# A change to a kernel

A Trainium2 kernel in raw Bass. Each change is traced through the code before it is run; then its result is given, and at the end why.

## The inputs

From the reference program:

~~~python
D_MODEL = 1024
BATCH = 1
SEQ = 256
DEPTH = 1
HEAD_DIM = 64
NSA_HEADS = 8
NSA_KV_HEADS = 2
NSA_GROUP = NSA_HEADS // NSA_KV_HEADS
SB_HEADS = 8
CMP_BLOCK = 32
CMP_STRIDE = 16
CMP_HIDDEN = HEAD_DIM
SEL_BLOCK = 64
SEL_TOPK = 16
WINDOW = 512
NSA_QBLOCK = 64
SB_QBLOCK = 128
N_BUCKETS = 32
MAX_DISTANCE = 128
D_FF = 4 * D_MODEL
EPS = 1e-6
FORCED_BONUS = 1e4
NEG_BLOCK = -1e9
NEG_LOGIT = -1e30
Q_A_W = NSA_HEADS * HEAD_DIM
KV_A_W = NSA_KV_HEADS * HEAD_DIM
GATE_A_W = NSA_HEADS * 3
SB_W = SB_HEADS * HEAD_DIM
IN_SPLITS = (Q_A_W, KV_A_W, KV_A_W, KV_A_W, KV_A_W, KV_A_W, KV_A_W, GATE_A_W, SB_W, SB_W, SB_W, D_MODEL, D_MODEL)
IN_WIDTH = Q_A_W + 6 * KV_A_W + GATE_A_W + 3 * SB_W + 2 * D_MODEL
MEM_LEN = 256
CHUNK = 128
SG_GROUPS = 8
SG_GROUP_DIM = 64
SG_WIDTH = SG_GROUPS * SG_GROUP_DIM
MLA_HEADS = 8
MLA_NOPE = 64
MLA_ROPE = 32
MLA_V = 64
MLA_QK = MLA_NOPE + MLA_ROPE
MLA_Q_RANK = 384
MLA_KV_RANK = 256
MLA_WIDTH = MLA_HEADS * MLA_V
MEM_HEADS = 4
COL_U = 0
def setup_inputs(seed=0):
    out = dict(first_inputs(seed))
    for name, value in second_inputs(seed + 1).items():
        if name != "x":
            out[name + "_2"] = value
    return out
def setup_inputs(seed=0):
    import zlib
    import numpy as np
    out = dict(_drawn_inputs(seed))
    spreads = {}
    factors = {'rel_bias': 3.27,
     'norm1_g': 8.0,
     'norm2_g': 5.325,
     'cmp_k_w1': 3.374,
     'cmp_k_w2': 3.211,
     'q_norm_g': 8.0,
     'k_norm_g': 8.0,
     'ffn1_norm_2': 2.901,
     'mix_norm_2': 2.846,
     'b_gate_2': 21.573,
     'sg_ln_g_2': 39.058,
     'sg_ln_b_2': 64.0,
     'mla_cq_norm_2': 8.0,
     'mla_ckv_norm_2': 8.0,
     'mla_q_norm_2': 8.0,
     'mla_k_norm_2': 8.0,
     'mem_norm_2': 8.0,
     'mem_q_norm_2': 8.0,
     'mem_k_norm_2': 8.0,
     'ffn2_norm_2': 10.623,
     'sg_b_2': 6.536}
    for name, (base, spread) in spreads.items():
        noise = np.random.default_rng([zlib.crc32(name.encode()), seed]).standard_normal(out[name].shape)
        drawn = base * np.exp(spread * noise) if base else spread * noise
        out[name] = __import__('jax').numpy.asarray(drawn.astype(out[name].dtype))
    for name, factor in factors.items():
        out[name] = (out[name] * factor).astype(out[name].dtype)
    return out
~~~

## The kernel

This version passes the check below. Parts that the changes do not touch are left out, as marked.

~~~python
from contextlib import ExitStack
import numpy as np
import concourse.bass as bass
from concourse import mybir
F32 = mybir.dt.float32
F32R = mybir.dt.float32r
I32 = mybir.dt.int32
ACT = mybir.ActivationFunctionType
ALU = mybir.AluOpType
AX = mybir.AxisListType
P = 128
T = 256
TT = T // P
D = 1024
KD = D // P
HD = 64
# ... lines 17 to 20 left out
N_CMP = 15
# ... lines 22 to 29 left out
C_BEFORE = ((0, 1, 2), (3, 4), (5, 6), (7,))
SPATIAL_AT = {2: (0,), 3: (1,), 4: (2,), 5: (3,), 6: (4,), 7: (5,), 8: (6, 7)}
SQ = 3
RING = 6
# ... lines 34 to 41 stand in the diff
               "qb0": 6, "qb1": 6, "qb2": 7, "qb3": 7}
BEFORE_FIRST = {"x_ss": 0, "bias": 1}
FIRST_SLOTS = 16
BIG = 12582912.0
# ... lines 46 to 53 left out
def span(first, n=P):
    return list(range(first, first + n))
def rot(cols):
    half = len(cols) // 2
    return cols[half:] + cols[:half]
def mla_q_cols(h):
    nope, rope = span(h * 96, 64), span(h * 96 + 64, 32)
    pe = rope + rot(rope)
    return nope + pe if h % 2 == 0 else pe + nope
def stream_chunks():
    out = []
    def stationary(name, cols, rows):
        for r in rows:
            out.append((name, r, cols))
    def moving(name, first, n, k):
        for kk in range(k):
            for j in range(n // P):
                out.append((name, span(kk * P), span(first + j * P)))
    full = [span(k * P) for k in range(KD)]
    half = [span(k * P) for k in range(4)]
    for k in range(KD):
        for c in (C_VS, C_VW, *(C_VB + j * P for j in range(4)), C_KC, C_VC):
            out.append(("w_in", span(k * P), span(c)))
        for c in (C_KB, C_QB):
            for b in range(4):
                out.append(("w_in", span(k * P), span(c + b * P)))
    stationary("w_in", span(C_GA), full)
    for c in (C_KS, C_KW):
        stationary("w_in", span(c), full)
    for b in range(4):
        stationary("w_in", span(b * HD, HD) + span((4 + b) * HD, HD), full)
    for name in ("cmp_k_w1", "cmp_v_w1"):
        for j in range(CMP_CHUNKS):
            out.append((name, j, None))
    for c in (C_MA, C_MB):
# ... lines 89 to 96 stand in the diff
        stationary("w_out", span(m * P), full)
    moving("mem_w_kv_2", 512, 512, KD)
    for m in range(KF):
        stationary("mlp_w1", span(m * P), full)
    for m in range(KD):
        stationary("mlp_w2", span(m * P), [span(k * P) for k in range(KF)])
    def swiglu(gu, down):
        for m in range(KF2):
            stationary(gu, span(m * P), full)
            stationary(gu, span(DFF2 + m * P), full)
        for m in range(KD):
            stationary(down, span(m * P), [span(k * P) for k in range(KF2)])
    swiglu("ffn1_w_gu_2", "ffn1_w_down_2")
    for b in range(3):
        stationary("w_in_2", span(D_CQ + b * P), full)
    for b in range(2):
        stationary("w_in_2", span(D_CKV + b * P), full)
    stationary("w_in_2", 4 * span(D_KR, 32), full)
    for b in range(4):
        stationary("w_in_2", span(D_QM + b * P), full)
    moving("w_in_2", D_V, 512, KD)
    for h in range(8):
        stationary("mla_w_uq_2", mla_q_cols(h), [span(k * P) for k in range(3)])
    for b in range(RAW_GATES):
        stationary("mla_w_ukv_2", span(2 * b * P, HD) + span((2 * b + 1) * P, HD), [span(0), span(P)])
        stationary("w_in_2", span(D_GATE + b * P), full)
    for k in range(2):
        for j in range(4):
            out.append(("mla_w_ukv_2", span(k * P), span(2 * j * P + HD, HD) + span((2 * j + 1) * P + HD, HD)))
    for b in range(4):
        stationary("w_in_2", span(D_U + b * P), full)
    for b in range(RAW_GATES, 24):
        stationary("w_in_2", span(D_GATE + b * P), full)
    for name in ("w_branch_a_2", "w_branch_b_2"):
        for m in range(KD):
            stationary(name, span(m * P), half)
    for k in range(KD // 2):
        for m in C_BEFORE[k]:
            stationary("w_branch_c_2", span(m * P), half)
        for m in range(MIX_EARLY):
            out.append(("w_out_2", full[k], span(m * P)))
    for m in range(KD):
        stationary("w_out_2", span(m * P), full[KD // 2:] if m < MIX_EARLY else full)
# ... lines 140 to 155 left out
MAT = {n: i for i, n in enumerate(MATRICES)}
def shape_constants():
# ... lines 158 to 171 left out
    window, block = k % (N_CMP + 3), q % N_CMP
    m[MAT["spread"]] = (((window == block) | (window == N_CMP + 1)) & (k // (N_CMP + 3) == q // N_CMP)
                        & (k < CMP_ROWS) & (q < 2 * N_CMP))
# ... lines 175 to 195 left out
def plan_psum():
    where, used = {}, [0] * 8
    for name, b in [*BEFORE_FIRST.items(), *FIRST_BANKS.items()]:
        where[name] = (b, used[b])
        used[b] += 1
    def turn(names, banks):
        for n, name in enumerate(names):
# ... lines 203 to 212 left out
    for m, b in enumerate(MIX_BANKS):
        where[f"mix2_{m}"] = (b, used[b])
        used[b] += 1
    return where
def proj_names():
    out = ["ga", "ks", "kw", "qa0", "qa2", "qa3"]
    out += ["cmp_hid_k", "cmp_hid_v", "ma0", "cmp_turn_k", "cmp_turn_v"]
# ... lines 220 to 227 stand in the diff
    out += [f"w2_{m}" for m in range(KD)]
    def swiglu(p):
        return [f"{p}{w}{m}" for m in range(KF2) for w in "gu"] + [f"{p}d{m}" for m in range(KD)]
# ... lines 231 to 239 left out
    return out
def attn_names():
    out = [f"ss_{n}" for n in ("ks", "kw", "qa0", "qa1", "qa2", "qa3")]
# ... lines 243 to 249 stand in the diff
def later_attn_names():
    out = []
    for b in range(4):
# ... lines 253 to 259 left out
    for i in range(12):
        if i < 11:
            out += [f"mla{i + 1}" if i < 7 else f"mem{i - 7}"]
        out += [f"mlat{i}" if i < 8 else f"memt{i - 8}"]
# ... lines 264 to 270 stand in the diff
    return out
ROW_X, ROW_MEM, ROW_1, ROW_2, ROW_3, ROW_4 = range(6)
def build(nc, stream, ada, c_d, x_t, mem_t, cols_d, mats_d, buckets_d, table_d, pos_d, cmp_w2_d,
# ... lines 274 to 276 left out
    with ExitStack() as ctx:
        def sb(name, shape, dt=F32):
# ... lines 279 to 293 left out
        def flat(t):
            return t.rearrange("p a b -> p (a b)")
# ... lines 296 to 299 left out
        ada_ring = sb("ada_ring", [P, ADA_RING, D])
# ... lines 301 to 309 left out
        body = sb_split("body", [P, 64, T])
        shared, wide = body[:, 0:32, :], body[:, 32:64, :]
# ... lines 312 to 315 left out
        bias = shared[:, 16:24, :]
        attn_a, attn_b = shared[:, 24:28, :], shared[:, 28:32, :]
        attn_c = bias[:, 0:4, :]
        k_squares = bias[:, 4:8, :]
        mem_hi, mem_lo = shared[:, 4:12, :], bias
        attn_a_lo1, attn_b_lo1 = pair_k[:, 0:4, :], pair_q[:, 4:8, :]
        attn_a_lo2, attn_c_lo2 = pair_q[:, 0:4, :], bias[:, 4:8, :]
        cmp_sb = attn_a[0:CMP_ROWS, 0, :].rearrange("p (w c) -> p w c", w=2)
        cmp_w2 = attn_a[:, 1, :].rearrange("p (w c) -> p w c", w=2)
        gates, merged = wide[:, 0:24, :], wide[:, 24:32, :]
        merged_lo1, merged_lo2 = wide[:, 16:24, :], pair_k
        mem_n, mem_squares, mem_n_lo = wide[:, 0:8, :], wide[:, 8:16, :], wide[:, 24:32, :]
# ... lines 328 to 336 left out
        attn_b_lo2 = flat(kcat[:, :, :])[:, 0:1024].rearrange("p (b t) -> p b t", t=T)
# ... lines 338 to 342 left out
        bias_cmp = sb("bias_cmp", [P, 8, TT, N_CMP])
        lines = sb("lines", [P, 1024])
        buckets, bias_line, sg_b = lines[0:33, 0:512], lines[0:8, 512:1024], lines[0:1, :]
        vcmp = lines[:, 0:256].rearrange("p (s c) -> p s c", s=2)
        table = sb("table", [33, 8])
        gate_tanh = sb("gate_tanh", [P, TT, 24])
# ... lines 349 to 354 stand in the diff
        kr = ada_flat[:, 1280:1792].rearrange("p (b t) -> p b t", t=T)
        pos = ada_flat[:, 1792:2048]
        sg_v = flat4(vcat[:, :, :, :, :])[:, 0:1024].rearrange("p (t c) -> p t c", t=TT)
        stats = sb("stats", [P, 2, 4, 6])
# ... lines 359 to 369 left out
        spare = [ada_ring[:, i, :] for i in range(ADA_RING)]
        spare += [flat(bias[:, 0:4, :]), flat(bias[:, 4:8, :]), flat(attn_b), flat(qa[:, :, :]), flat(mem_v[:, :, :])]
        spare += [flat(pair_q[:, 4 * i:4 * i + 4, :]) for i in range(2)]
# ... lines 373 to 377 left out
        ada_full = [sem(f"ada_full{i}") for i in range(ADA_RING)]
# ... lines 379 to 382 left out
        loaded = {n: sem(f"loaded_{n}") for n in ("c", "x", "x_end", "mem", "mem_end", "mem_back", "cols", "mats", "bias_in", "small", "pos", "sg", "bias")}
# ... lines 384 to 397 left out
        sb_log_ready, softplus_ready, sb_logits_ready = sem("sb_log_ready"), sem("softplus_ready"), sem("sb_logits_ready")
        logits_ready, weights_raw, weights_ready = sem("logits_ready"), sem("weights_raw"), sem("weights_ready")
# ... lines 400 to 420 left out
        def evacuated(eng, name):
            b, k = where[name]
            eng.wait_ge(bank_free[b], k + 1)
# ... lines 424 to 440 left out
        def splitter(split):
            at = {"next": 0}
            def ahead(name, reach=HALVES):
                while at["next"] < len(split_slots) and split_slots[at["next"]] < slot_at[name] + reach:
                    split(at["next"], split_slots[at["next"]])
                    at["next"] += 1
# ... lines 447 to 470 left out
        def _(sp):
# ... lines 472 to 481 left out
            for half, name in ((slice(0, 4), "x"), (slice(4, 8), "x_end")):
                sp.dma_start(x[:, half, :], x_t[:, half, :]).then_inc(loaded[name], 16)
# ... lines 484 to 491 left out
            for k in range(RING // 2, KD):
# ... lines 493 to 497 left out
                if k == KD // 2:
                    for half, name in ((slice(0, 4), "mem"), (slice(4, 8), "mem_end")):
                        sp.dma_start(mem_n[:, half, :], mem_t[:, half, :]).then_inc(loaded[name], 16)
# ... lines 501 to 520 left out
        def _(pe):
            at = {"chunk": 0, "owed": 0, "squares": 0}
# ... lines 523 to 554 left out
            def project(name, k, rhs, ready=None):
                ps = claim(name)
                hi, lo = rhs
                for i in range(k):
                    chunk = at["chunk"]
                    w_hi, w_lo = take()
                    if ready:
                        ready(i)
                    give_back(mm(ps[:, 0:T], w_hi, R(hi[:, i, :]), i == 0), chunk)
                    mm(ps[:, 0:T], w_hi, R(lo[:, i, :]))
                    ins = mm(ps[:, 0:T], w_lo, R(hi[:, i, :]), stop=i == k - 1)
                done(ins, name)
# ... lines 567 to 641 left out
            u_parts, hidden_parts, mem_parts = (u, u_lo), (hidden, hidden_lo), (mem_hi, mem_lo)
# ... lines 643 to 721 left out
            def cmp_turn():
                for w, n in enumerate("kv"):
                    evacuated(pe, f"cmp_hid_{n}")
                    ps = claim(f"cmp_turn_{n}")
                    done(mm(ps[:, 0:2 * N_CMP], cmp_sb[:, w, :], mats[0:CMP_ROWS, MAT["spread"], 0:2 * N_CMP],
                            True, True), f"cmp_turn_{n}")
                evacuated(pe, "ga")
# ... lines 729 to 732 left out
            def cmp_out():
                evacuated(pe, "cmp_turn_k")
                ps = claim("cmp_out_k")
                done(mm(ps[:, 0:N_CMP], cmp_w2[:, 0, :], cmp_turned[:, 0, 0:N_CMP], True, True), "cmp_out_k")
                evacuated(pe, "cmp_turn_v")
                ps = claim("cmp_out_v")
                done(mm(ps[0:N_CMP, 0:P], cmp_turned[:, 1, 0:N_CMP], cmp_w2[:, 1, :], True, True), "cmp_out_v")
            def cmp_sum():
                evacuated(pe, "cmp_out_k")
                done(mm(claim("ss_cmp")[:, 0:N_CMP], mat("halves"), cmp_k[:, 1, 0:N_CMP], True, True), "ss_cmp")
            def sb_scores(b):
                evacuated(pe, f"kb{b}")
                evacuated(pe, f"qb{b}")
                heads = [(2 * b + s, own, claim(f"sbz{2 * b + s}")) for s, own in enumerate((LO, HI))]
# ... lines 747 to 762 left out
            def pair_values(b, name, weights):
                ps = claim(name)
                for s, own in enumerate((LO, HI)):
                    mm(ps[own, 0:T], pair_v[:, 0, 2 * b + s, own], weights(s)[:, 0:T], True)
                for s, own in enumerate((LO, HI)):
                    ins = mm(ps[own, P:T], pair_v[:, 1, 2 * b + s, own], weights(s)[:, T:T + P], stop=True)
                done(ins, name)
            def sb_values(b):
                for s in range(2):
                    evacuated(pe, f"sbz{2 * b + s}")
                pair_values(b, f"sbo{b}", lambda s: sbw[:, s, 3, :])
            def nsa_scores(b):
                heads = [(2 * b + s, qa[own, b, 0:P], qa[own, b, P:T], kcat[own, s, :]) for s, own in enumerate((LO, HI))]
                def both_tiles(k, at):
                    k = k[:, at:at + P]
                    return bass.AP(k.tensor, k.offset, [k.ap[0], [272, 2], [1, P]])
                for c in "ba":
                    for i, *_ in heads:
                        claim(f"nsa{i}{c}")
                for i, q0, q1, k in heads:
                    mm(bank(f"nsa{i}b")[:, 0:T], q1, both_tiles(k, 0), True)
                for i, q0, q1, k in heads:
                    done(mm(bank(f"nsa{i}b")[:, T:2 * T], q1, both_tiles(k, P), stop=True), f"nsa{i}b")
                for i, q0, q1, k in heads:
                    mm(bank(f"nsa{i}a")[:, 0:272], q0, k[:, 0:272], True)
                for i, q0, q1, k in heads:
                    done(mm(bank(f"nsa{i}a")[:, 272:288], q1, k[:, T:272], stop=True), f"nsa{i}a")
            def turn_block(ps, at_col, src):
# ... lines 791 to 797 stand in the diff
                    ps = bank(f"nsat{i}{c}")
                    late = T + br * T
                    turn_block(ps, 0, w[:, br * P:(br + 1) * P])
                    turn_block(ps, P, w[:, late:late + P])
                    done(turn_block(ps, T, w[:, late + P:late + T]), f"nsat{i}{c}")
            def nsa_values(b):
                name = f"nsao{b}"
                ps = claim(name)
                for br, c in enumerate("sw"):
                    for s in range(2):
                        evacuated(pe, f"nsat{2 * b + s}{c}")
                    for s, own in enumerate((LO, HI)):
                        mm(ps[own, 0:T], vcat[:, 0, br, s, own], turned[:, s, br, 0:T], br == 0)
                    for s, own in enumerate((LO, HI)):
                        mm(ps[own, P:T], vcat[:, 1, br, s, own], turned[:, s, br, T:T + P])
                for s, own in enumerate((LO, HI)):
                    ins = mm(ps[own, 0:T], vcmp[:, s, own], turned_c[:, s, :, :], stop=True)
                done(ins, name)
            evacuated(pe, "vsb0")
            evacuated(pe, "vsb1")
            sb_scores(0)
            for h in range(8):
                project(f"ma{h}", KD, u_parts)
# ... lines 821 to 830 left out
                sb_logits(h)
                if h == 6:
                    for n in ("vsw0", "vsw1", "ks", "kw", "qa0", "qa1", "qa2", "qa3", "cmp_out_v"):
# ... lines 834 to 844 stand in the diff
            nsa_values(3)
            for m in range(KD):
# ... lines 847 to 854 stand in the diff
            for m in range(KD):
                project(f"mix{m}", KD, (merged, merged_lo1), (lambda i: pe.wait_ge(merged_ready, i + 1)) if m == 0 else None)
            project_tokens(["mem_v0", "mem_v1"], KD, mem_parts, 512, lambda: sum_gathered("x1_ss", ROW_1))
            project_first("w1_0", u_parts, u_rounded, u_ready, ROW_1 * KD)
            for m in range(1, KF):
                (project_wide if m >= W1_WIDE else project)(f"w1_{m}", KD, u_parts)
            for m in range(KD):
                project_wide(f"w2_{m}", KF, hidden_parts, (lambda i: pe.wait_ge(hidden_ready, i + 1)) if m == 0 else None)
            def swiglu(p, row, before):
                project_first(f"{p}g0", u_parts, u_rounded, u_ready, row * KD)
                sum_gathered(f"x{row - ROW_1 + 1}_ss", row)
                project_wide(f"{p}u0", KD, u_parts)
                for m in range(1, KF2):
                    project_wide(f"{p}g{m}", KD, u_parts)
                    project_wide(f"{p}u{m}", KD, u_parts)
# ... lines 870 to 874 left out
            project("cq1", KD, raw_parts)
            project("cq2", KD, raw_parts)
            project_first("ckv0", u_parts, u_rounded, u_ready, ROW_3 * KD)
            sum_squares("cq", "ones", 3)
            project("ckv1", KD, u_parts)
            project("kr", KD, u_parts)
            sum_squares("ckv", "ones", 2)
            project("qm0", KD, u_parts)
            project("qm1", KD, u_parts)
            sum_squares("qm0", "ones")
            project("qm2", KD, u_parts)
            sum_squares("qm1", "ones")
            project("qm3", KD, u_parts)
            sum_squares("qm2", "ones")
            evacuated(pe, "kr")
            done(mm(claim("kr_rot")[:, 0:T], mat("rotate"), kr[:, 0, :], True, True), "kr_rot")
            project_tokens(["sv0", "sv1"], KD, u_parts, 512, lambda: sum_squares("qm3", "ones"))
            for h in range(8):
                project(f"uq{h}", 3, (latent, latent_lo), (lambda i: pe.wait_ge(latent_ready, i + 1)) if h == 0 else None)
# ... lines 894 to 901 left out
            for b in range(RAW_GATES):
                project(f"uk{b}", 2, kv_latent, (lambda i: pe.wait_ge(latent_ready, 4 + i)) if b == 0 else None)
                if b == 0:
                    sum_squares("uq7", "q_odd")
                project(f"gate{b}", KD, u_parts)
                sum_k_squares(b)
            project_tokens(["uv0", "uv1"], 2, kv_latent, 512)
            for b in range(2):
                project(f"su{b}", KD, u_parts)
            def scores(i):
                if i < 8:
                    ps = claim(f"mla{i}")
                    mm(ps[:, 0:P], pair_q[:, i, 0:P], pair_k[:, i, 0:P], True)
                    done(mm(ps[:, P:384], pair_q[:, i, P:T], pair_k[:, i, :], stop=True), f"mla{i}")
                else:
                    h = i - 8
                    evacuated(pe, f"qm{h}")
# ... lines 919 to 958 left out
            for i in range(12):
# ... lines 960 to 966 left out
                else:
                    for m in range(KD):
# ... lines 969 to 974 left out
                        project(f"br_b{m}", 4, (attn_b, attn_b_lo2), (lambda i: evacuated(pe, f"mlao{i}")) if m == 0 else None)
# ... lines 976 to 990 left out
            def mix_step(m, k):
                chunk = at["chunk"]
# ... lines 993 to 998 left out
            for k in range(KD // 2):
                for m in C_BEFORE[k]:
                    project(f"br_c{m}", 4, (attn_c, attn_c_lo2), (lambda i: evacuated(pe, f"memo{i}")) if m == 0 else None)
# ... lines 1002 to 1004 left out
            for m in range(MIX_EARLY):
# ... lines 1006 to 1009 left out
                slot_at[f"mix2_{m}"] = (at["chunk"] - 1) // SLOT
                if m not in (0, 2):
                    ins.then_inc(bank_full[MIX_BANKS[m]], MIX_BANKS.count(MIX_BANKS[m]))
            for m in range(MIX_EARLY, KD):
                project(f"mix2_{m}", KD, (merged, merged_lo2))
            swiglu("f2", ROW_4, KF + KF2)
        @block.gpsimd
        def _(pool):
            def load_ada(first, last):
                for n in range(first, last):
                    pool.wait_ge(ada_summed, ADA_EARLY + max(n - ADA_RING + 1, 0))
                    pool.dma_start(ada_ring[:, n % ADA_RING, :], ada[ADA_EARLY + n]).then_inc(ada_full[n % ADA_RING], 16)
            at = {"q": first_of_pool, "gathered": 0}
# ... lines 1023 to 1028 left out
            evacuated(pool, "bias")
            pool.memset(vcmp, 0.0).then_inc(zeros_ready, 1)
            pool.dma_start(bias_rows, bias_line).then_inc(bias_stored, 16)
            pool.memset(bias_cmp[:, :, 0, :], NEG).then_inc(bias_cmp_filled, 1)
            load_ada(0, ADA_RING)
# ... lines 1034 to 1039 stand in the diff
            pool.dma_start(mem_parts_kept[1], R(mem_n_lo)).then_inc(mem_stored, 16)
            pool.wait_ge(bias_cmp_filled, 1)
# ... lines 1042 to 1048 stand in the diff
                    at["q"] += 1
                    if by_pool(q):
                        split_slot(q)
            def gather_squares(row, last, meanwhile=None):
                for i in range(1, gathered_blocks(row)):
# ... lines 1054 to 1056 left out
                    if i < gathered_blocks(row) - 1:
                        at["gathered"] += 1
                        ins.then_inc(row_gathering, 1)
                        pool.wait_ge(row_gathering, at["gathered"])
# ... lines 1061 to 1065 left out
            split_slots_until("mb0")
            evacuated(pool, "sbz7")
# ... lines 1068 to 1070 left out
            evacuated(pool, "nsa7a")
            pool.dma_start(R(mem_lo), mem_parts_kept[1]).then_inc(loaded["mem_back"], 16)
            load_ada(ADA_UP, ADA_MIX)
            gather_squares(ROW_1, "mix", lambda i: load_ada(ADA_MIX + i - 1, ADA_MIX + i))
            split_slots_until("mem_v1")
            load_ada(ADA_MIX + gathered_blocks(ROW_1) - 1, 48 - ADA_EARLY)
# ... lines 1077 to 1089 left out
        def _(act):
# ... lines 1091 to 1102 left out
            def taken(name):
                ahead(name)
                evacuated(act, name)
# ... lines 1106 to 1110 left out
            def inv_rms(name, width, last_reader):
# ... lines 1112 to 1118 left out
                a(rinv[:, n % 2, :], log_ms[:, :], ACT.Exp, scale=-0.5).then_inc(rinv_ready, 1)
                act.wait_ge(rinv_ready, n + 1)
            def row_square(dst, src, ready=None):
                for i in range(KD):
                    if ready:
                        ready(i)
                    a(dst[:, i, :], src[:, i, :], ACT.Square).then_inc(row_squares_ready, 1)
            def row_inv(name, reach=HALVES):
# ... lines 1127 to 1130 left out
                a(row_rinv[:, :], log_ms[:, :], ACT.Exp, scale=-0.5).then_inc(row_rinv_ready, 1)
# ... lines 1132 to 1136 left out
            def shift_row(row, shift, meanwhile=None):
                for i in range(KD):
# ... lines 1139 to 1141 left out
                    a(R(u[:, i, :]), u_lo[:, i, :], ACT.Identity,
                      bias=mod[:, shift * 8 + i:shift * 8 + i + 1]).then_inc(u_rounded, 1)
# ... lines 1144 to 1146 left out
            def spread_heads(dst, name):
                output(name)
                src = bank(name)[:, :].rearrange("p (b s d) -> p b s d", s=2, d=HD)
                dst = dst.rearrange("p (b s) c -> p b s c", s=2)
# ... lines 1151 to 1156 left out
            a(c_tanh, c_row, ACT.Tanh, scale=0.5).then_inc(c_tanh_ready, 1)
            nc.scalar.preload_act_table_set("natural_log_exp_and_others")
            act.wait_ge(loaded["cols"], 16)
            row_inv("x_ss", 0)
            full(act, "bias")
            free(a(bias_line, bank("bias")[0:8, :], ACT.Copy, scale=HD ** 0.5), "bias")
            for k in range(KD):
# ... lines 1164 to 1166 left out
                a(R(u[:, k, :]), u_lo[:, k, :], ACT.Identity, bias=mod[:, k:k + 1]).then_inc(u_rounded, 1)
# ... lines 1168 to 1174 left out
            for t in range(TT):
                src = bank(f"vsw{t}")[:, t * T:(t + 1) * T].rearrange("p (r s d) -> p r s d", r=2, d=HD)
                a(vcat[:, t, :, 0, 0:HD], src[:, :, 0, :], ACT.Copy)
                free(a(vcat[:, t, :, 1, HD:P], src[:, :, 1, :], ACT.Copy), f"vsw{t}")
            for t in range(TT):
                spread_heads(pair_v[:, t, :, :], f"vsb{t}")
            for w, n in enumerate(("kc", "vc")):
                output(n)
                for h, own in enumerate((LO, HI)):
                    for e, rr in enumerate((LO, HI)):
# ... lines 1185 to 1194 left out
            square("ks")
            row_inv("mem_ss")
            square("kw")
            key_blocks(2)
            inv_rms("ks", HD, None)
            for b in range(4):
                square(f"qa{b}")
                inv_rms(f"qa{b - 1}" if b else "kw", HD, (lambda: taken((None, "ks", "kw", "qa0")[b])) if b else None)
# ... lines 1203 to 1207 left out
            for w, n in enumerate("kv"):
                copy(cmp_sb[:, w, :].rearrange("p (r c) -> p r c", r=2), f"cmp_hid_{n}",
                     bank(f"cmp_hid_{n}")[0:CMP_ROWS, 0:HD].unsqueeze(1).to_broadcast([CMP_ROWS, 2, HD]))
                if n == "k":
                    inv_rms("qa3", HD, lambda: taken("qa1"))
            def sb_log(h):
                output(f"sbz{h}")
                w = sbw[:, h % 2, :, :]
                step(a(w[:, 0, :], bank(f"sbz{h}")[:, 0:384], ACT.Abs))
                step(a(w[:, 0, :], w[:, 0, :], ACT.Exp, scale=-1.0))
                a(w[:, 1, :], w[:, 0, :], ACT.Ln, bias=1.0).then_inc(sb_log_ready, 1)
# ... lines 1219 to 1227 stand in the diff
                    for w, n in enumerate("kv"):
                        output(f"cmp_turn_{n}")
                        for s, rr in enumerate((LO, HI)):
                            ins = a(cmp_tanh[rr, w, 0:N_CMP], bank(f"cmp_turn_{n}")[rr, s * N_CMP:(s + 1) * N_CMP], ACT.Tanh, scale=0.5)
                        ins.then_inc(cmp_tanh_ready, 1)
                    output("ga_turn")
                    free(a(gate_tanh[:, :, :], bank("ga_turn")[:, 0:48].rearrange("p (t g) -> p t g", t=TT), ACT.Tanh, scale=0.5), "ga_turn")
                    nc.scalar.preload_act_table_set("natural_log_exp_and_others")
                if h == 1:
                    output("cmp_out_k")
                    a(cmp_k[:, 0, 0:N_CMP], bank("cmp_out_k")[:, 0:N_CMP], ACT.Copy)
                    free(a(cmp_k[:, 1, 0:N_CMP], bank("cmp_out_k")[:, 0:N_CMP], ACT.Square), "cmp_out_k")
# ... lines 1240 to 1242 left out
                    a(vcmp[0:N_CMP, 0, 0:HD], ps[0:N_CMP, 0:HD], ACT.Copy)
                    free(a(vcmp[0:N_CMP, 1, HD:P], ps[0:N_CMP, HD:P], ACT.Copy), "cmp_out_v")
                if h == 2:
                    output("ss_cmp")
                    free(a(cmp_k[:, 2, 0:N_CMP], bank("ss_cmp")[:, 0:N_CMP], ACT.Ln, scale=1.0 / HD, bias=col("eps")), "ss_cmp")
                    taken("ss_cmp")
# ... lines 1249 to 1271 stand in the diff
                if i < 7:
                    nsa_exp(i + 1)
                for br, c in enumerate("sw"):
# ... lines 1275 to 1277 left out
                    free(a(turned_c[0:N_CMP, i % 2, br, :], ps[0:N_CMP, 384:512], ACT.Copy), f"nsat{i}{c}")
                if i % 2 == 0:
                    taken(f"ma{i + 1}")
                    a(gates[:, i:i + 2, :], gates[:, i:i + 2, :], ACT.Tanh, scale=0.5).then_inc(tanh_ready, 1)
            def round_merged(before, lo, first=None, then=None):
                for m in range(KD):
                    if first:
                        first(m)
                    if before == 0 or m == 0:
                        ahead(f"{'up_sb' if before == 0 else 'br_c'}{m}")
# ... lines 1288 to 1302 left out
            nc.scalar.preload_act_table_set("natural_log_exp_and_others")
# ... lines 1304 to 1309 left out
            nc.scalar.preload_act_table_set("silu_and_others")
            def copy_half(dst, name):
                output(name)
                a(dst, bank(name)[:, T:2 * T], ACT.Copy).then_inc(half_copied, 1)
# ... lines 1314 to 1326 left out
            def round_and_square(row, last, i, gain, after):
                if after is None:
                    ahead(f"{last}{i}")
                evacuated(act, f"{last}{i}")
                a(R(u[:, i, :]), x[:, i, :], ACT.Copy, scale=col(gain, i)).then_inc(u_rounded, 1)
# ... lines 1332 to 1358 left out
            def round_raw(i):
                taken(f"f1d{i}")
                a(R(raw[:, i, :]), x[:, i, :], ACT.Copy, scale=col("mix_norm_2", i)).then_inc(raw_rounded, 1)
# ... lines 1362 to 1426 left out
            a(sg_stat[:, :, 9], sg_stat[:, :, 8], ACT.Exp, scale=-0.5).then_inc(sg_dev_ready, 1)
            nc.scalar.preload_act_table_set("exp_and_others")
            def attend(i):
# ... lines 1430 to 1432 left out
                else:
                    ps = bank(f"mem{i - 8}")
                    ahead(f"mem{i - 8}")
                    act.wait_ge(logits_ready, i + 1)
                    a(w[:, 0:T], ps[:, 0:T], ACT.Exp, scale=P ** -0.5, bias=stats[:, i % 2, 0, 0:1],
                      accum_out=stats[:, i % 2, 1, 0:1])
                    a(w[:, T:2 * T], ps[:, T:2 * T], ACT.Exp, scale=P ** -0.5, bias=stats[:, i % 2, 0, 1:2],
                      accum_out=stats[:, i % 2, 1, 1:2]).then_inc(weights_raw, 1)
                    act.wait_ge(weights_raw, 8 + i + 1)
# ... lines 1442 to 1448 left out
            for i in range(12):
                if i < 10:
                    two_gates(2 * i + RAW_GATES)
                if i < RAW_GATES:
                    taken(f"gate{i}")
                    a(gates[:, i, :], gates[:, i, :], ACT.Tanh, scale=0.5, bias=half_bias[:, i:i + 1]).then_inc(raw_gate_ready, 1)
# ... lines 1455 to 1470 left out
        def _(dve):
# ... lines 1472 to 1520 left out
            def ada_sum(w, j, c):
                at = j * KD + c
                v.tensor_tensor_reduce(out=w, in0=w, in1=c_row, scale=0.5, scalar=col("ada_b", at), op0=ALU.mult, op1=ALU.add,
                                       accum_out=mod[:, at:at + 1]).then_inc(ada_summed, 1)
            def ada_step():
                n = n_ada[0]
                n_ada[0] += 1
                dve.wait_ge(ada_full[n % ADA_RING], 16 * (n // ADA_RING + 1))
                ada_sum(ada_ring[:, n % ADA_RING, :], 2 + n // KD, n % KD)
                if n == KD - 1:
                    dve.wait_ge(ada_summed, ADA_EARLY + KD)
                    v.tensor_scalar(mod[:, ada_part(2)], mod[:, ada_part(2)], 0.5, None, ALU.mult).then_inc(mod_ready, 1)
                if n == 3 * KD - 1:
                    dve.wait_ge(ada_summed, ADA_EARLY + 3 * KD)
                    v.scalar_tensor_tensor(out=mod[:, ada_part(4)], in0=mod[:, ada_part(4)], scalar=1.0, in1=gains("norm2_g"),
                                           op0=ALU.add, op1=ALU.mult).then_inc(mod_ready, 1)
# ... lines 1537 to 1546 left out
            def scaled(k):
                scale = mod[:, KD + k:KD + k + 1]
                dve.wait_ge(ada_summed, 2 * k + 1)
                step(v.scalar_tensor_tensor(out=scale, in0=scale, scalar=1.0, in1=col("norm1_g", k), op0=ALU.add, op1=ALU.mult))
                dve.wait_ge(row_rinv_ready, ROW_X + 1)
                v.scalar_tensor_tensor(out=u_lo[:, k, :], in0=x[:, k, :], scalar=scale, in1=row_rinv[:, :],
# ... lines 1553 to 1567 left out
            for i, n in enumerate((4, 2, 1)):
                v.tensor_tensor(mem_squares[:, 0:n, :], mem_squares[:, 0:n, :], mem_squares[:, n:2 * n, :], ALU.add).then_inc(mem_summed, 1)
                dve.wait_ge(mem_summed, i + 1)
            for b in range(4):
# ... lines 1572 to 1577 stand in the diff
                r = take_rinv()
                late = 272 + off
                for s, rr in enumerate((LO, HI)):
                    for first, dst in ((0, off), (P, late)):
                        ins = v.scalar_tensor_tensor(out=kcat[rr, s, dst:dst + P], in0=bank(n)[rr, first:first + P],
                                                     scalar=col("k_slc_norm" if n == "ks" else "k_win_norm", 0, rr),
                                                     in1=r[rr, first:first + P], op0=ALU.mult, op1=ALU.mult)
                free(ins, n)
            dve.wait_ge(zeros_ready, 3)
            def both_keys():
                key_norms("ks", 0)
# ... lines 1589 to 1598 stand in the diff
                dve.wait_ge(sb_log_ready, h + 1)
                w = sbw[:, h % 2, :, :]
                step(v.scalar_tensor_tensor(out=w[:, 2, :], in0=bank(f"sbz{h}")[:, 0:384], scalar=0.0, in1=w[:, 1, :],
                                            op0=ALU.max, op1=ALU.add))
# ... lines 1603 to 1605 left out
            for h in range(8):
                if h == 0:
                    for w, n in enumerate("kv"):
                        ahead(f"cmp_turn_{n}")
                        dve.wait_ge(cmp_tanh_ready, w + 1)
                        th = cmp_tanh[:, w, 0:N_CMP]
                        step(v.tensor_scalar(th, th, 0.5, 0.5, ALU.mult, ALU.add))
                        for s, rr in enumerate((LO, HI)):
                            ins = v.tensor_tensor(cmp_turned[rr, w, 0:N_CMP], cmp_tanh[rr, w, 0:N_CMP],
                                                  bank(f"cmp_turn_{n}")[rr, s * N_CMP:(s + 1) * N_CMP], ALU.mult)
# ... lines 1616 to 1622 left out
                if h == 2:
                    ahead("ss_cmp")
                    dve.wait_ge(cmp_rinv_ready, 1)
                    for s, rr in enumerate((LO, HI)):
                        ins = v.scalar_tensor_tensor(out=kcat[rr, s, T:T + N_CMP], in0=cmp_k[rr, 0, 0:N_CMP],
                                                     scalar=col("k_cmp_norm", 0, rr), in1=cmp_k[rr, 3, 0:N_CMP],
# ... lines 1629 to 1631 left out
                    softplus(h + 1)
                for _ in range(ADA_SB[h]):
                    ada_step()
                if h and h % 2 == 0:
# ... lines 1636 to 1642 stand in the diff
                    n = b.shape[1]
                    return v.tensor_tensor_reduce(out=w[:, at:at + n], in0=ps, in1=b, scale=-HD ** -0.5, scalar=-NEG, op0=ALU.add, op1=ALU.min,
                                                  accum_out=st[:, 0, k:k + 1])
                own, all_keys = backwards(bias[:, h, :], P - 1, P), backwards(bias[:, h, :], T - 1, T)
                full(dve, f"nsa{i}b")
                ps = bank(f"nsa{i}b")
                add(T, ps[:, 0:T], all_keys, 2)
                free(add(2 * T, ps[:, T:2 * T], all_keys, 3), f"nsa{i}b")
                full(dve, f"nsa{i}a")
                ps = bank(f"nsa{i}a")
                add(0, ps[:, 0:P], own, 0)
                add(P, ps[:, P:T], own, 1)
                add(768, ps[:, T:T + N_CMP], bias_cmp[:, h, 0, :], 4)
                free(add(784, ps[:, 272:272 + N_CMP], bias_cmp[:, h, 1, :], 5), f"nsa{i}a")
            def scale_weights(i, n, parts, gate=None):
                dve.wait_ge(weights_raw, i + 1)
                st = stats[:, i % 2, :, :]
                step(v.tensor_scalar(st[:, 2, 0:n], st[:, 1, 0:n], 1e-30, None, ALU.max))
                step(v.reciprocal(st[:, 3 if gate is None else 2, 0:n], st[:, 2, 0:n]))
                if gate is not None:
                    step(v.tensor_tensor(st[:, 3, 0:n], st[:, 2, 0:n], gate, ALU.mult))
                for k, p in enumerate(parts):
# ... lines 1665 to 1681 stand in the diff
                if i < 7:
                    nsa_scale(i + 1)
                if i and i % 2 == 0:
                    split_output(attn_a[:, i // 2 - 1, :], attn_a_lo1[:, i // 2 - 1, :], f"nsao{i // 2 - 1}")
# ... lines 1686 to 1693 left out
            for m in range(KD):
                dve.wait_ge(tanh_ready, m // 2 + 1)
                taken(f"mb{m}")
                for n, g, dst in ((f"up_nsa{m}", m, merged_lo1[:, m, :]), (f"up_sb{m}", 8 + m, part[:, m % 2, :])):
                    output(n)
                    free(v.scalar_tensor_tensor(out=dst, in0=gates[:, g, :], scalar=1.0, in1=bank(n)[:, 0:T],
                                                op0=ALU.add, op1=ALU.mult), n)
                taken(f"up_nsa{m}")
                taken(f"up_sb{m}")
# ... lines 1703 to 1708 left out
                if m in ADA_IN_UP:
                    ada_step()
            rest_of_merged(KD - 1, KD - 1, merged_lo1)
            def add_residual(name, m, gate, half=0, reach=True):
# ... lines 1713 to 1715 left out
                free(v.scalar_tensor_tensor(out=x[:, m, :], in0=bank(name)[:, half * T:(half + 1) * T], scalar=gate, in1=x[:, m, :],
                                            op0=ALU.mult, op1=ALU.add), name)
            dve.wait_ge(mod_ready, 1)
            for m in range(KD):
                if m in ADA_IN_MIX:
                    ada_step()
# ... lines 1722 to 1901 left out
            def logits(i):
                w, st = logit[:, 1 - i % 2, :], stats[:, i % 2, :, :]
                if i >= 2:
                    output(f"mlat{i - 2}" if i < 10 else f"memt{i - 10}")
                if i < 8:
# ... lines 1907 to 1909 left out
                    scale = 96 ** -0.5
# ... lines 1911 to 1916 left out
                    v.tensor_reduce(out=st[:, 0, 1:2], in_=w[:, P:384], axis=AX.X, op=ALU.max, negate=True).then_inc(logits_ready, 1)
                else:
# ... lines 1919 to 1922 left out
                    v.tensor_scalar(st[:, 0, 0:2], st[:, 0, 2:4], P ** -0.5, None, ALU.mult).then_inc(logits_ready, 1)
# ... lines 1924 to 1997 left out
def lay_out(a):
# ... lines 1999 to 2005 left out
    src = dict(sq)
    for n in ("cmp_k_w1", "cmp_v_w1"):
        pairs = sq[n].reshape(2 * CMP_CHUNKS, P, HD)
        src[n] = np.concatenate([pairs[0::2], pairs[1::2]], axis=2)
# ... lines 2010 to 2057 left out
~~~

## The check

Each version is built for the chip and then run in the instruction-level simulator with its race detector on. The run must end, and the outputs must be finite and agree with the reference within bounds. A version can fail by a data race, a semaphore race, a deadlock, NaN or inf, wrong values, a read of memory that it has not written, or a refusal by the build. The simulator fills memory that was never written with NaN and refuses most reads of bytes that still belong to an earlier tile.

## Change 1, to the kernel above

~~~diff
--- before.py
+++ after.py
@@ -34,8 +34,8 @@
 HALVES = 4
 ADA_RING = 3
 ADA_EARLY = 16
-ADA_SB = (2, 1, 1, 2, 1, 2, 1, 0)
-ADA_BEFORE_SB, ADA_IN_UP, ADA_IN_MIX = 6, (0, 2, 4), (0, 1, 2, 5, 6)
+ADA_SB = (2, 1, 1, 2, 1, 2, 0, 0)
+ADA_IN_KEYS, ADA_BEFORE_SB, ADA_IN_UP, ADA_IN_MIX = 2, 5, (0, 2, 4, 6), (0, 1, 2, 4, 5, 6)
 ADA_UP = ADA_BEFORE_SB + sum(ADA_SB) + ADA_RING
 ADA_MIX = ADA_UP + len(ADA_IN_UP)
 FIRST_BANKS = {"vsb0": 0, "vsb1": 1, "vsw0": 2, "vsw1": 2, "kc": 3, "vc": 3, "kb0": 4, "kb1": 4, "kb2": 5, "kb3": 5,
@@ -89,8 +89,11 @@
         for b in range(KD):
             stationary("w_in", span(c + b * P), full)
     for m in range(KD):
+        if m == 0:
+            stationary("w_up_sb", span(m * P), half)
         stationary("w_up_nsa", span(m * P), [span(b * HD, HD) + span((4 + b) * HD, HD) for b in range(4)])
-        stationary("w_up_sb", span(m * P), half)
+        if m:
+            stationary("w_up_sb", span(m * P), half)
         if m % 2 == 0:
             stationary("mem_w_kv_2", span(m // 2 * P), full)
     for m in range(KD):
@@ -220,8 +223,8 @@
     out += ["ga_turn", "ma1", "cmp_out_k", "cmp_out_v", "ma2", "ma3", "ma4"]
     return out
 def later_proj_names():
-    out = []
-    for m in range(KD):
+    out = ["up_sb0", "up_nsa1", "up_nsa0", "up_sb1"]
+    for m in range(2, KD):
         out += [f"up_nsa{m}", f"up_sb{m}"]
     out += [f"mix{m}" for m in range(KD)]
     out += [f"w1_{m}" for m in range(KF)]
@@ -243,7 +246,7 @@
     out += ["sbz0", "sbz1", "sbz2", "sbz3", "ss_cmp", "sbz4", "sbz5"]
     return out
 def selection_names():
-    out = [("sbz6", 1), ("sbz7", 2), ("ma5", 0), ("ma6", 0), ("ma7", 0)]
+    out = [("sbz6", 1), ("sbz7", 2), ("sbo3", 1), ("ma5", 0), ("ma6", 0), ("ma7", 0)]
     for i in range(8):
         out += [(f"nsa{i}a", 3 + i % 2 * 2), (f"nsa{i}b", 4 + i % 2 * 2), (f"mb{i}", 0), (f"nsat{i}s", 2), (f"nsat{i}w", 7)]
     return out + [(f"nsao{b}", 1) for b in range(4)]
@@ -264,7 +267,7 @@
         out += ["sg{}{}".format(*divmod(n, TT)) for n in SPATIAL_AT.get(i, ())]
     return out
 def long_names():
-    return ["mem_ss", "qa1"] + [f"sbo{b}" for b in range(4)]
+    return ["mem_ss", "qa1"] + [f"sbo{b}" for b in range(3)]
 def later_long_names():
     out = ["x1_ss", "x2_ss", "x3_ss"]
     out += [f"mlao{b}" for b in range(4)] + [f"memo{b}" for b in range(4)] + ["x4_ss"]
@@ -349,6 +352,7 @@
         gate_t = sb("gate_t", [P, 8, 6])
         sbw = flat(wide[:, 16:28, :]).rearrange("p (a b c) -> p a b c", a=2, b=4)
         logit = flat(wide[:, 24:32, :]).rearrange("p (a b) -> p a b", a=2)
+        nsa_weights = [flat(wide[:, 28:32, :]), flat(wide[:, 16:20, :])]
         ada_flat = flat(ada_acc[:, :, :])
         latent_lo = wide[:, 24:29, :]
         latent = ada_flat[:, 0:1280].rearrange("p (b t) -> p b t", t=T)
@@ -791,7 +795,7 @@
                 return nc.tensor.transpose(ps[:, at_col:at_col + P], src, mat("ident"))
             def nsa_turn(i):
                 pe.wait_ge(weights_ready, i + 1)
-                w = logit[:, 1 - i % 2, :]
+                w = nsa_weights[i % 2]
                 for t, c in enumerate("sw"):
                     turn_block(claim(f"nsat{i}{c}")[0:N_CMP], 384, w[:, 768 + 16 * t:768 + 16 * t + N_CMP])
                 for br, c in enumerate("sw"):
@@ -834,11 +838,17 @@
                         evacuated(pe, n)
                     pe.wait_ge(cmp_k_ready, 1)
                     nsa_scores(0)
+            project("mb0", KD, u_parts)
             sb_values(3)
+            def up_sb(m):
+                project(f"up_sb{m}", 4, (attn_b, attn_b_lo1), (lambda i: evacuated(pe, f"sbo{i}")) if m == 0 else None)
             for i in range(8):
-                project(f"mb{i}", KD, u_parts)
+                if i:
+                    project(f"mb{i}", KD, u_parts)
                 if i and i % 2 == 0:
                     nsa_values(i // 2 - 1)
+                if i == 7:
+                    up_sb(0)
                 nsa_turn(i)
                 if i % 2 == 0 and i < 6:
                     nsa_scores(i // 2 + 1)
@@ -847,8 +857,9 @@
                 project(f"up_nsa{m}", 4, (attn_a, attn_a_lo1), (lambda i: evacuated(pe, f"nsao{i}")) if m == 0 else None)
                 if m % 2:
                     sum_squares(f"mem_k{m // 2}", "ones")
-                project(f"up_sb{m}", 4, (attn_b, attn_b_lo1), (lambda i: evacuated(pe, f"sbo{i}")) if m == 0 else None)
-                if m == 0:
+                if m:
+                    up_sb(m)
+                else:
                     pe.wait_ge(loaded["mem_back"], 32)
                 if m % 2 == 0:
                     project(f"mem_k{m // 2}", KD, mem_parts)
@@ -1034,6 +1045,7 @@
             pool.wait_ge(bias_stored, 16)
             pool.dma_start(bias, bass.AP(bias_rows.tensor, bias_rows.offset, [[1, P], [512, 8], [1, T]])
                            ).then_inc(loaded["bias"], 16)
+            load_ada(ADA_RING, ADA_RING + ADA_IN_KEYS)
             pool.wait_ge(u_rounded, (ROW_MEM + 1) * KD)
             pool.dma_start(mem_parts_kept[0], R(mem_n)).then_inc(mem_stored, 16)
             pool.wait_ge(u_ready, (ROW_MEM + 1) * KD)
@@ -1042,7 +1054,7 @@
             pool.wait_ge(loaded["bias"], 16)
             for t, seen in enumerate((P // CMP_STRIDE - 1, N_CMP)):
                 pool.tensor_copy(bias_cmp[:, :, t, 0:seen], backwards(bias, (seen - 1) * CMP_STRIDE, seen, CMP_STRIDE)).then_inc(lines_ready, 1)
-            load_ada(ADA_RING, ADA_UP)
+            load_ada(ADA_RING + ADA_IN_KEYS, ADA_UP)
             def split_slots_until(name):
                 while at["q"] < len(split_slots) and split_slots[at["q"]] < slot_at[name] + HALVES:
                     q = at["q"]
@@ -1219,9 +1231,25 @@
             def sb_exp(h):
                 act.wait_ge(sb_logits_ready, h + 1)
                 free(a(sbw[:, h % 2, 3, :], bank(f"sbz{h}")[:, 0:384], ACT.Exp), f"sbz{h}")
+            def exps(i, parts):
+                if i < 8:
+                    ahead(f"nsa{i}a")
+                    evacuated(act, f"nsa{i}a")
+                else:
+                    ahead(f"mla{i - 8}")
+                    act.wait_ge(logits_ready, i - 8 + 1)
+                for k, (src, dst) in parts.items():
+                    ins = a(dst, src, ACT.Exp, scale=-1.0 if i < 8 else 1.0, bias=stats[:, i % 2, 0, k:k + 1], accum_out=stats[:, i % 2, 1, k:k + 1])
+                ins.then_inc(weights_raw, 1)
+            def nsa_exp(i):
+                w = nsa_weights[i % 2]
+                at = [w[:, 0:128], w[:, 128:256], w[:, 256:512], w[:, 512:768], w[:, 768:768 + N_CMP], w[:, 784:784 + N_CMP]]
+                exps(i, {k: (s, s) for k, s in enumerate(at)})
             act.wait_ge(mem_stored, 32)
             sb_log(0)
             for h in range(8):
+                if h == 7:
+                    nc.scalar.preload_act_table_set("exp_and_others")
                 copy(gates[:, h, :], f"ma{h}")
                 if h == 0:
                     nc.scalar.preload_act_table_set("exp_and_others")
@@ -1249,23 +1277,9 @@
                     a(cmp_k[:, 3, 0:N_CMP], cmp_k[:, 2, 0:N_CMP], ACT.Exp, scale=-0.5).then_inc(cmp_rinv_ready, 1)
                 if h < 7:
                     sb_log(h + 1)
+                else:
+                    nsa_exp(0)
                 sb_exp(h)
-            def exps(i, parts):
-                if i < 8:
-                    ahead(f"nsa{i}a")
-                    evacuated(act, f"nsa{i}a")
-                else:
-                    ahead(f"mla{i - 8}")
-                    act.wait_ge(logits_ready, i - 8 + 1)
-                for k, (src, dst) in parts.items():
-                    ins = a(dst, src, ACT.Exp, scale=-1.0 if i < 8 else 1.0, bias=stats[:, i % 2, 0, k:k + 1], accum_out=stats[:, i % 2, 1, k:k + 1])
-                ins.then_inc(weights_raw, 1)
-            def nsa_exp(i):
-                w = logit[:, 1 - i % 2, :]
-                at = [w[:, 0:128], w[:, 128:256], w[:, 256:512], w[:, 512:768], w[:, 768:768 + N_CMP], w[:, 784:784 + N_CMP]]
-                exps(i, {k: (s, s) for k, s in enumerate(at)})
-            nsa_exp(0)
-            nc.scalar.preload_act_table_set("exp_and_others")
             for i in range(8):
                 output(f"mb{i}")
                 free(a(gates[:, 8 + i, :], bank(f"mb{i}")[:, 0:T], ACT.Tanh, scale=0.5), f"mb{i}")
@@ -1572,6 +1586,9 @@
                 ahead("vsw0", 3 + b // 2)
                 full(dve, f"qb{b}")
                 free(v.tensor_scalar(pair_q[:, b, :], bank(f"qb{b}")[:, b % 2 * T:(b % 2 + 1) * T], HD ** -0.5, None, ALU.mult), f"qb{b}")
+            for i in range(ADA_IN_KEYS):
+                ahead("ks", i + 1)
+                ada_step()
             ahead("ks")
             def key_norms(n, off):
                 ahead("ss_" + n)
@@ -1589,10 +1606,9 @@
                 key_norms("kw", P)
             norm_row(mem_n, mem_n_lo, mem_n, gains("mem_norm_2"), ROW_MEM, None, both_keys)
             for b in range(4):
-                ada_step()
+                if b < ADA_BEFORE_SB - ADA_IN_KEYS:
+                    ada_step()
                 normalise(f"qa{b}", [qa[:, b, :]], "q_norm")
-            for _ in range(ADA_BEFORE_SB - 4):
-                ada_step()
             before = mat("before")
             def softplus(h):
                 ahead(f"sbz{h}")
@@ -1636,7 +1652,7 @@
                     split_output(attn_b[:, h // 2 - 1, :], attn_b_lo1[:, h // 2 - 1, :], f"sbo{h // 2 - 1}")
             def nsa_logits(i):
                 h = i // 2 + 4 * (i % 2)
-                w, st = logit[:, 1 - i % 2, :], stats[:, i % 2, :, :]
+                w, st = nsa_weights[i % 2], stats[:, i % 2, :, :]
                 if i >= 2:
                     full(dve, f"nsat{i - 2}w")
                 def add(at, ps, b, k):
@@ -1665,17 +1681,17 @@
                     ins = v.tensor_scalar(p, p, st[:, 3, k:k + 1], None, ALU.mult)
                 ins.then_inc(weights_ready, 1)
             def nsa_scale(i):
-                w = logit[:, 1 - i % 2, :]
+                w = nsa_weights[i % 2]
                 scale_weights(i, 6, [w[:, 0:128], w[:, 128:256], w[:, 256:512], w[:, 512:768], w[:, 768:768 + N_CMP],
                                      w[:, 784:784 + N_CMP]], gate_t[:, i // 2 + 4 * (i % 2), :])
             dve.wait_ge(loaded["bias"], 16)
             dve.wait_ge(lines_ready, 2)
             dve.wait_ge(mem_stored, 32)
             nsa_logits(0)
+            nsa_logits(1)
             dve.wait_ge(gate_t_ready, TT)
             nsa_scale(0)
             split_output(attn_b[:, 3, :], attn_b_lo1[:, 3, :], "sbo3")
-            nsa_logits(1)
             for i in range(8):
                 if i < 6:
                     nsa_logits(i + 2)
~~~

### Trace

1. The diff, in order.
- Constants: ADA_SB drops one step; ADA_IN_KEYS = 2, ADA_BEFORE_SB = 5, ADA_IN_UP gains 6, ADA_IN_MIX becomes (0,1,2,4,5,6). Touches `ada_ring`, `ada_full`, `ada_summed`.
- Stream: `w_up_sb` block 0 precedes `w_up_nsa` block 0.
- PSUM plan: first later projections reordered; `sbo3` moves from the long names to bank 1.
- `nsa_weights`: even heads use wide 28:32, odd heads wide 16:20 (formerly 24:28).
- PE: `mb0` before `sb_values(3)`; `up_sb(0)` at i = 7 before `nsa_turn(7)`.
- Pool: `load_ada` split at 3, 5 and ADA_UP.
- ACT: `exps`/`nsa_exp` defined earlier; `nsa_exp(0)` before `sb_exp(7)`; table preload at h = 7.
- DVE: two ada steps before the key norms, three among the qa norms; `nsa_logits(1)` before `nsa_scale(0)`.

2. Stream against PE. Chunks run mb7, up_sb0, up_nsa0, mem_k0, up_nsa1, up_sb1. PE runs `project("mb7")`, `up_sb(0)`, turn 7, `nsa_values(3)`, up_nsa0, mem_k0, up_nsa1, up_sb1. `sb_values(3)` uses no chunk, so moving mb0 ahead of it leaves the chunk order alone. These match.

3. Does wide 16:20 still hold live softplus data when `nsa_logits(1)` writes it? `sbw` is wide 16:28, 3072 columns; head parity 0 owns 0..1535, in parts of 384. The odd weights use columns 0..798, so they meet parts 0, 1 and 2 of parity 0, last used by head 6.
- Parts 0 and 1: ACT writes them in `sb_log(6)`, ending in `sb_log_ready`; DVE waits for 7 in `softplus(6)`, before `nsa_logits(1)` in its own queue.
- Part 2: written by DVE, read by PE in `sb_logits(6)`. PE issues `nsa_scores(0)` after `sb_logits(h)` at h = 6, and `full(dve, "nsa1b")` waits for a later matmul. The Trainium skill's TensorE page says matmuls complete in program order, so that read has ended.
- Part 3 (1152..1535), written by `sb_exp(6)` and read by `sb_values(3)`, lies outside 0..1023.

Head 7's parity is 1536..3071, also outside. Old 24:28 overlapped head 7; the new place does not. No race here.

4. The later tenant of wide 16:20 is `merged_lo1`. DVE first writes it after `output("up_nsa0")`, and PE issues up_nsa0 after `nsa_turn(7)`, so turn 7's reads are over. Layer-one gates use wide 0:16. Reuse between heads is guarded by `full(dve, f"nsat{i - 2}w")`, the last transpose group of the old weights. In `nsa_turn` the `w` group is issued last, so this covers both.

5. The ACT/DVE cycle at h = 7. ACT: copy ma7, `nsa_exp(0)`, `sb_exp(7)`. `nsa_exp(0)` waits for nsa0a to be freed by `nsa_logits(0)`. Could that logits call wait on `sb_exp(7)`? Its printed waits are bias, lines_ready, mem_stored, nsa0b and nsa0a. PE makes the scores at h = 6. DVE's last preceding output is sbo2 (h = 6), needing heads 4 and 5 only. DVE then does `nsa_logits(1)`, `nsa_scale(0)` (weights_raw 1, now available earlier), then waits sbo3. sbo3 needs mb0 and `sb_exp(7)`; ACT goes there straight after `nsa_exp(0)`. mb0 needs bank 0 freed from ma7, which ACT has copied. No cycle in the printed lines. The body of `split_output` and the split shares are left out.

6. Bank 1: order is sbz6, sbo3, nsao0..3. `sb_values(3)` waits for sbz6 and sbz7 to be evacuated, then claims sbo3. nsao0 is claimed at i = 2; DVE frees sbo3 after `nsa_scale(0)`, before nsao0 is needed. `up_sb(0)` waits `evacuated(pe, f"sbo{i}")`, so it reads all four finished attn_b blocks. mem_back does not touch attn_b (shared 28:32).

7. Bank of up_sb0. The list is up_sb0, up_nsa1, up_nsa0, up_sb1. `turn` and its bank tuple are left out. With two banks, up_nsa0 would follow up_sb0, while DVE frees up_nsa first: a hang. With three or more, up_sb0, up_nsa1 and up_nsa0 lie apart, and up_sb1 reuses at most up_sb0's bank, freed in m = 0. If up_sb0's bank were 2 or 7 it would wait on nsat7, which comes later: also a hang. Bank 0 (mb7) would be free once ACT evacuates mb7, before it waits on nsat7. Swapping up_nsa1 and up_nsa0 fits a tuple starting at bank 0, but the printed lines cannot settle it.

8. Ada count. Steps: 2 + 3 + 9 = 14 before the ups, +4 = 18, +6 = 24; formerly 6 + 10 + 3 + 5 = 24. So n = 7 and n = 23 still raise mod_ready, and n = 23 is still in the mix. ADA_UP = 17, ADA_MIX = 21.
- `load_ada(3, 5)`: n = 3 waits 17, n = 4 waits 18; DVE steps 0 and 1 in the key section provide them from loads 0 and 1, already issued. Pool's next wait, u_rounded for the mem row, depends on DVE work after those steps, so nothing turns back.
- Middle, `load_ada(5, 17)`: n = 16 waits 30, i.e. 14 steps, reached at h = 5. Steps 2, 3, 4 among the qa norms use loads 2, 3, 4; step 5 at h = 0 uses load 5, issued once the mem row is stored.
- `load_ada(17, 21)`: n = 17 waits 31 (step at m = 0), n = 20 waits 34 (the step at m = 6). Step 17 at m = 6 needs load 17, issued earlier.

9. Pool now stays in `load_ada(17, 21)` until m = 6 rather than m = 4. Could PE starve for slots that Pool splits? Pool next enters `gather_squares(ROW_1, "mix", …)`, and later `split_slots_until("mem_v1")`. PE likely finished every up block without a Pool split before too, and mem_back is queued ahead of the loads. That wait adds no dependence on a Pool split.

10. Mix loads. Iteration i loads n = 20 + i and waits 18 + i steps: i = 1 wants step m = 0, i = 4 wants m = 4. Formerly i = 4 already wanted m = 5, so the new wait is one step looser. DVE needs load 21 at m = 4, 22 at m = 5, 23 at m = 6, issued in iterations 1, 2 and 3, beside earlier blocks. No cycle.

11. Split reach. `ahead("ks", 1)` and `ahead("ks", 2)` only shorten the reach before `ahead("ks")`; the ada waits between them are for DMAs. At i = 7, ACT's `output("mb7")` and DVE's earlier nsao2 reach four slots, which spans mb7 and up_sb0 (12 chunks) if a slot holds four chunks or more; SLOT is not printed.

12. ACT tables. The preload at h = 7 follows the last `sb_log` (called at h = 6), so no Ln is left there. The ScalarE page puts exp and tanh in `exp_and_others`, with copy in every set. Moving `exps` up keeps it in scope for its later users.

13. Ranking: the riskiest new access is the write of wide 16:20 by `nsa_logits(1)`, closed by `sb_logits(h)` standing before `nsa_scores(0)` and by `full(dve, f"nsa{i}b")`. The possible fault that remains is a hang through the unseen bank tuple or split shares; none is shown. The forecast is that the version passes.

Verdict before the run: it passes the check (chance of passing: 82 in 100).

### Result

The version passed the check. It also gave the right result on a Trainium2 chip.

## Why change 1 passed

A near version failed with a data race:

~~~text
RaceCondition: Single-core race (core 0)
WRITE(body) without proper synchronization with prior op READ(body) which is PE instruction #816, but this WRITE is only synchronized with PE instructions through #790.
Prior Instruction I-1181 :  PE Matmult wait:S[softplus_ready]>=8 out=[dt.float32@bank2_set:[[512, 128], [1, 256]]] in=[dt.float32@body_set+14592:[[16384, 128], [1, 256]], dt.float32@mats_set+768:[[1536, 128], [1, 128]]] start_tensor_calc=False stop_tensor_calc=False tile_size=(128, 128) tile_position=(0, 0) 
[cut]
~~~

From that version to this one:

~~~diff
--- before.py
+++ after.py
@@ -353,4 +353,5 @@
         sbw = flat(wide[:, 16:28, :]).rearrange("p (a b c) -> p a b c", a=2, b=4)
         logit = flat(wide[:, 24:32, :]).rearrange("p (a b) -> p a b", a=2)
+        nsa_weights = [flat(wide[:, 28:32, :]), flat(wide[:, 16:20, :])]
         ada_flat = flat(ada_acc[:, :, :])
         latent_lo = wide[:, 24:29, :]
@@ -795,5 +796,5 @@
             def nsa_turn(i):
                 pe.wait_ge(weights_ready, i + 1)
-                w = logit[:, 1 - i % 2, :]
+                w = nsa_weights[i % 2]
                 for t, c in enumerate("sw"):
                     turn_block(claim(f"nsat{i}{c}")[0:N_CMP], 384, w[:, 768 + 16 * t:768 + 16 * t + N_CMP])
@@ -1242,5 +1243,5 @@
                 ins.then_inc(weights_raw, 1)
             def nsa_exp(i):
-                w = logit[:, 1 - i % 2, :]
+                w = nsa_weights[i % 2]
                 at = [w[:, 0:128], w[:, 128:256], w[:, 256:512], w[:, 512:768], w[:, 768:768 + N_CMP], w[:, 784:784 + N_CMP]]
                 exps(i, {k: (s, s) for k, s in enumerate(at)})
@@ -1652,5 +1653,5 @@
             def nsa_logits(i):
                 h = i // 2 + 4 * (i % 2)
-                w, st = logit[:, 1 - i % 2, :], stats[:, i % 2, :, :]
+                w, st = nsa_weights[i % 2], stats[:, i % 2, :, :]
                 if i >= 2:
                     full(dve, f"nsat{i - 2}w")
@@ -1681,5 +1682,5 @@
                 ins.then_inc(weights_ready, 1)
             def nsa_scale(i):
-                w = logit[:, 1 - i % 2, :]
+                w = nsa_weights[i % 2]
                 scale_weights(i, 6, [w[:, 0:128], w[:, 128:256], w[:, 256:512], w[:, 512:768], w[:, 768:768 + N_CMP],
                                      w[:, 784:784 + N_CMP]], gate_t[:, i // 2 + 4 * (i % 2), :])
~~~

The tightest place is `nsa_logits(1)`, which the change moves ahead of `nsa_scale(0)` and of `split_output(attn_b[:, 3, :], ...)`. DVE then writes the odd head's weights before anything on its queue has waited for the last stick-breaking head's `sb_logits` matmuls. With `logit[:, 1 - i % 2, :]` the odd weights are `wide[:, 24:28, :]`. `sbw` covers wide 16:28, and its odd parity spans columns 1536 to 3071, so blocks 24 to 27 (columns 2048 to 3071) hold the end of head 7's part 1, its part 2 (2304 to 2687) and its part 3.

The near version's message fits this. The PE matmul waits `softplus_ready` >= 8, so it belongs to head 7. It reads body at 14592; wide starts at 32 * 256 = 8192 and sbw at 12288, so 14592 is sbw column 2304, the start of head 7's part 2. The racing write, likely from `nsa_logits(1)`, is ordered only with PE through #790, the read being #816.

`nsa_weights = [flat(wide[:, 28:32, :]), flat(wide[:, 16:20, :])]` puts odd weights on sbw columns 0 to 798, head 6's parts 0 to 2. PE issues `sb_logits(6)` before `nsa_scores(0)`, so `full(dve, f"nsa{i}b")` covers that read. The deciding rule comes from the message: a write must be ordered after the earlier read.

The trace in hindsight. The forecast was right. Step 3 decided it: it placed the new odd weights on parts 0 to 2 of head 6, cleared part 3 and head 7, and named the wait that orders them.

Step 10 holds on a recount. Formerly 6 + 10 + 3 = 19 steps were done before the mix and ADA_MIX was 22, so iteration i loaded n = 21 + i and needed 19 + i steps; i = 4 needed the fourth of (0, 1, 2, 5, 6), so m = 5. Now 18 steps are done before the mix and iteration i needs 18 + i; i = 4 needs the fourth of (0, 1, 2, 4, 5, 6), so m = 4, one step looser.

Steps 5, 7 and 11 rested on left-out lines; the pass settles their hang doubts for the simulator.

To carry over. When a write into an aliased scratch buffer is moved earlier on its queue, map its columns onto the previous tenant's parts and check that a wait already met covers the last reads and writes of each overlapped part, by whichever engine.
